# Hybrid block: bidirectional state-space mixing, pooling branch, squared-ReLU MLP, adaptive norms

A Trainium2 kernel in Tile, and a series of changes to it. Each change is traced through the code, then its result is given.

The kernel processes 1024 tokens in two blocks of 512, with features on the 128 partitions in eight groups. Many weights come in pieces listed in `order`; `next_piece` loads each, splits it into a high and a low float32r part, and `mm3` forms three matmuls per product in PSUM. The mixer combines decayed state-space outputs with box-pooling features, and the MLP uses a seven-product matrix scheme in which `s_group` consumes operands while `next_op` and `Refill` prepare the next ones. Intermediate results go through DRAM tiles such as `hid_d`, written from the GpSimd queue and read back from the Sync queue. Tracked tile accesses and the `bufs` slots of each tag order the engines.

## The inputs

The reference program's inputs, by name, type and shape:

~~~text
x: float32 [1, 1024, 1024]
c: float32 [1, 1024]
ctx: float32 [1, 256, 1024]
c_ctx: float32 [1024]
w_ada: float32 [1, 1024, 6144]
b_ada: float32 [1, 6144]
pre_mix_g: float32 [1, 1024]
post_mix_g: float32 [1, 1024]
pre_mlp_g: float32 [1, 1024]
post_mlp_g: float32 [1, 1024]
w_in: float32 [1, 1024, 3616]
conv_w: float32 [1, 5, 1536]
conv_b: float32 [1, 1536]
dt_bias: float32 [1, 2, 16]
a_log: float32 [1, 2, 16]
d_skip: float32 [1, 16]
ssm_norm_w: float32 [1, 1024]
pool_w: float32 [1, 4, 256, 256]
pool_scale: float32 [1, 1024]
w_out: float32 [1, 2048, 1024]
w_mlp1: float32 [1, 1024, 4096]
w_mlp2: float32 [1, 4096, 1024]
~~~

## The kernel

This version passes the check below. Parts that the changes do not touch are left out, as marked.

~~~python
from contextlib import ExitStack
import numpy as np
import concourse.bass as bass
import concourse.tile as tile
from concourse import mybir
F32 = mybir.dt.float32
F32R = mybir.dt.float32r
AF = mybir.ActivationFunctionType
ALU = mybir.AluOpType
PSUM = bass.MemoryType.PSUM
DRAM = bass.MemoryType.DRAM
P = 128
KT = 8
T = 1024
TB = 512
TC = 256
NB = T // TB
NCL = T // P
NCC = TC // P
H = 16
GW = 64
GR = T // GW
EPS = 1e-6
WINDOWS = (2, 4, 8, 16)
_VEC = {}
_NV = 0
# ... lines 27 to 32 left out
_MATS = ("ident", "U", "L", "SU", "SL", "ones", "c1024", "c512", "sel")
PX, PB, PC, PZ, PU = 0, 8, 10, 12, 20
def hybrid_block(ctx, tc, A):
    nc = tc.nc
    ve, ac, gp, pe, sy = nc.vector, nc.scalar, nc.gpsimd, nc.tensor, nc.sync
    class Pool:
        def __init__(self, stack, name, bufs, width=TB, nsq=4, **kw):
            kw.setdefault("reuse_waits", "tile")
            self.pool = stack.enter_context(tc.tile_pool(name=name, bufs=bufs, **kw))
            self.width, self.nsq = width, nsq
        def tile(self, *a, **kw):
            return self.pool.tile(*a, **kw)
    def new_pool(stack, name, bufs, **kw):
        return Pool(stack, name, bufs, **kw)
    const = ctx.enter_context(tc.tile_pool(name="const", bufs=1))
    dram = ctx.enter_context(tc.tile_pool(name="dram", bufs=1, space=DRAM))
    psd = ctx.enter_context(tc.tile_pool(name="psd", bufs=3, space=PSUM))
    psy = ctx.enter_context(tc.tile_pool(name="psy", bufs=1, space=PSUM))
    psm = ctx.enter_context(tc.tile_pool(name="psm", bufs=2, space=PSUM))
    poolA = ctx.enter_context(tc.tile_pool(name="poolA", bufs=4))
    wp = ctx.enter_context(tc.tile_pool(name="wp", bufs=2))
    def dense_ps(name):
        return psd.tile([P, TB], F32, tag="d", name=name)
    def pair_ps(name):
        return psm.tile([P, 2, TB], F32, tag="m", name=name)
    def misc_ps(name):
        return pair_ps(name)[:, 0]
    def stt(out, in0, s, in1, op0, op1):
        return ve.scalar_tensor_tensor(out=out, in0=in0, scalar=s, in1=in1, op0=op0, op1=op1)
    def stt_acc(out, a, b, total):
        return ve.scalar_tensor_tensor(out=out, in0=a, scalar=1.0, in1=b, op0=ALU.mult, op1=ALU.mult,
                                accum_out=total)
    def tt(out, a, b, op, eng=ve):
        eng.tensor_tensor(out=out, in0=a, in1=b, op=op)
    def act(out, in_, f, bias=0.0, scale=1.0):
        return ac.activation(out=out, in_=in_, func=f, bias=bias, scale=scale)
    def after(ins, prev):
        tc.add_manual_dep(
            ins.ins, prev.ins.name,
            mybir.DependencyInfo(mybir.DependencyClass.NoSync, mybir.DependencyReason.DATA),
            reason="order")
        return ins
    def ln_exp_tables():
        tc.keep_in_program_order(ac.preload_act_table_set("natural_log_exp_and_others"))
    vec = const.tile([P, _NV], F32, name="vec")
    sy.dma_start(vec, A["vec"])
    mats = const.tile([P, len(_MATS), P], F32, name="mats")
    sy.dma_start(mats, A["mats"])
    eps = const.tile([P, 1], F32, name="eps")
# ... lines 82 to 84 left out
    M = {n: mats[:, i, :] for i, n in enumerate(_MATS)}
    def V(name, i=0, n=None):
        a, b = _VEC[name]
        return vec[:, a + i : (b if n is None else a + i + n)]
    def load_raw(src, k=KT):
        raw = wp.tile([P, KT, P], F32, tag="raw", name="raw")
        sy.dma_start(raw[:, :k], src)
        return raw, k
    last_split = [None]
    def split_raw(raw, k=KT):
        hi = wp.tile([P, KT, P], F32R, tag="whi", name="whi")
        last_split[0] = act(hi[:, :k], raw[:, :k], AF.Copy)
        lo = wp.tile([P, KT, P], F32R, tag="wlo", name="wlo")
        tt(lo[:, :k], raw[:, :k], hi[:, :k].bitcast(F32), ALU.subtract)
        return hi, lo
    W = A["w_in"]
    order = [W[PB], W[PB + 1]] + [W[PX + m] for m in range(8)]
    order += [W[PB], W[PB + 1], W[PC], W[PC + 1]]
    for m in range(8):
        order += [W[PX + m], W[PZ + m]]
    units = [("u", 0), ("u", 1), ("u", 2), ("u", 3), ("u", 4), ("o", 0), ("u", 5), ("o", 1), ("u", 6), ("o", 2),
             ("u", 7), ("o", 3), ("o", 4), ("o", 5), ("p", 0), ("o", 6), ("p", 1), ("o", 7), ("p", 2), ("p", 3)]
    for kind, i in units:
        order.append({"u": W[PU + i], "o": A["w_out"][0, i], "p": ("pool", i)}[kind])
    for m in (0, 1, 2, 3, 4, 5, 6, 7, 2, 3, 4, 5, 6, 7):
        order.append(A["w_out"][1, m])
    order += [A["w_mlp1"][m] for m in (0, 4, 1, 5, 2, 6)] * 2
    raws, loaded = [], []
    used = [0]
    def fetch_raw(upto):
        while len(raws) < min(upto, len(order)):
            src = order[len(raws)]
            if isinstance(src, tuple):
                raws.append(load_raw(A["pool_w"][src[1]].rearrange("p m k c -> p (m k) c"), 4))
            else:
                raws.append(load_raw(src))
    def fetch(upto):
        while len(loaded) < min(upto, len(order)):
            fetch_raw(len(loaded) + 1)
            loaded.append(split_raw(*raws[len(loaded)]))
    def next_piece(ahead=1):
        i = used[0]
        used[0] += 1
        fetch(i + 1 + ahead)
        return loaded[i]
    last_mm = [None]
    def mm3(out, w, rhs, k0=0, kn=KT, rk0=0, start=True, stop=True, cols=None):
        whi, wlo = w
        rhi, rlo = rhs
        c = slice(None) if cols is None else cols
        for k in range(kn):
            a, b = whi[:, k0 + k, :], wlo[:, k0 + k, :]
            r, s = rhi[:, rk0 + k, c], rlo[:, rk0 + k, c]
            ins = pe.matmul(out, a, r, start=start and k == 0, stop=False)
            first = ins if k == 0 else first
            pe.matmul(out, a, s, start=False, stop=False)
            last_mm[0] = pe.matmul(out, b, r, start=False, stop=stop and k == kn - 1)
        return first
    def split(src, hi, lo):
        act(hi, src, AF.Copy)
        tt(lo, src, hi.bitcast(F32), ALU.subtract)
    class SumSq:
        def __init__(self, n, nk, name, pool):
            self.pair = pair_ps(name)
            self.ps = self.pair[:, 0]
            self.n, self.nk, self.k, self.q, self.pool = n, nk, 0, [], pool
        def tmp(self):
            return self.pool.tile([P, self.pool.width], F32, tag="sq", name="sq", bufs=self.pool.nsq)[:, : self.n]
        def add(self, src, later=False, sq=None):
            sq = self.tmp() if sq is None else sq
            ins = act(sq, src, AF.Square)
            self.q.append(sq)
            if len(self.q) == 4 and not later:
                self.round()
            return ins
        def round(self):
            mms = [pe.matmul(self.ps[32 * g : 32 * g + 32, : self.n], M["ones"][:, :32], self.q[g],
                             start=self.k == 0, stop=self.k + 4 == self.nk) for g in range(4)]
            self.q = []
            self.k += 4
            return mms[0]
        def rstd(self, comb, r=None):
            n = self.n
            part = self.tmp()
            act(part, self.ps[:, :n], AF.Copy)
            tot = self.pair[:, 1]
            pe.matmul(tot[:, :n], M[comb], part, start=True, stop=True)
            q = self.tmp()
            if r is None:
                r = self.pool.tile([P, self.pool.width], F32, tag="rs_r", name="rs_r", bufs=1)[:, :n]
            act(q, tot[:, :n], AF.Ln, bias=eps)
            self.exp = act(r, q, AF.Exp, scale=-0.5)
            act(q, r, AF.Square)
            stt(q, tot[:, :n], EPS, q, ALU.add, ALU.mult)
            stt(r, q, -3.0, r, ALU.add, ALU.mult)
            return r
    def modulated(src, r, G, sh, hi, lo, pool):
        n = src.shape[-1]
        t = pool.tile([P, pool.width], F32, tag="modt", name="modt", bufs=2)[:, :n]
        stt(t, src, G, r, ALU.mult, ALU.mult)
        act(hi, t, AF.Identity, bias=sh)
        return stt(lo, t, sh, hi.bitcast(F32), ALU.add, ALU.subtract)
    ada1 = const.tile([P, 16, 2], F32, name="ada1")
    G1 = const.tile([P, 8, 2], F32, name="G1")
    ada2 = const.tile([P, 32], F32, name="ada2")
    dtb = const.tile([P, 2, H], F32, name="dtb")
    aneg = const.tile([P, 2, H], F32, name="aneg")
    esR = ctx.enter_context(ExitStack())
    hctx = new_pool(esR, "hctx", 1, side="right")
    hc_hi = hctx.tile([P, KT, TC], F32R, name="hc_hi")
    hc_lo = hctx.tile([P, KT, TC], F32R, name="hc_lo")
# ... lines 196 to 198 left out
    cs = stW.tile([P, 8, 32], F32, name="cs")
# ... lines 200 to 202 left out
    xc = stW.tile([P, KT, TC], F32, name="xc")
    sy.dma_start(xc, A["ctxT"])
    wada = []
    for j in range(4):
        for hf in range(2):
            w = stW.tile([P, 4, TB], F32, tag="wada", name="wada", bufs=4)
# ... lines 209 to 216 left out
    def ada_mm(j):
        ps = dense_ps("adaps")
        for k in range(KT):
            g = k % 4
            last = pe.matmul(ps[32 * g : 32 * g + 32, :], cs[:, k, :], wada[2 * j + k // 4][:, k % 4, :],
                             start=k < 4, stop=k >= 4)
        ada_last.append(last)
        row = stW.tile([P, TB], F32, tag="row", name="row", bufs=2)
        act(row, ps, AF.Copy)
        return row
# ... lines 227 to 250 left out
    def ctx_early(j):
        for i in range(2):
            first = mm3(early[i][:, :TC], loaded[i], hc, k0=2 * j, kn=2, rk0=2 * j, start=j == 0, stop=j == 3)
            if i == 0 and j == 0:
                after(first, ada_last[3])
# ... lines 256 to 264 left out
    for b in range(NB):
        x_t = st0.tile([P, KT, TB], F32, name=f"xb{b}")
# ... lines 267 to 273 left out
    h_hi = [poolA.tile([P, KT, TB], F32R, tag="A", name=f"h_hi{b}") for b in range(NB)]
    h_lo = [poolA.tile([P, KT, TB], F32R, tag="A", name=f"h_lo{b}") for b in range(NB)]
    hb = [(h_hi[b], h_lo[b]) for b in range(NB)]
    last_exp, x_done = [None], [None]
    def x_norm():
        for b in range(NB):
# ... lines 280 to 288 left out
            for k in range(KT):
                x_done[0] = modulated(xb[b][:, k, :], r, G1[:, k, 0:1], ada1[:, k, 0:1], h_hi[b][:, k, :],
                          h_lo[b][:, k, :], st0)
                if k % 2:
                    yield
    def step(g, n=1):
        for _ in range(n):
            next(g, None)
# ... lines 297 to 306 left out
    w_l = ssd.tile([P, 2, NCL, H], F32, name="w_l")
    et_l = ssd.tile([P, NCL, 2, H], F32, name="et_l")
    LH = ssd.tile([P, KT, 2, P], F32R, name="LH")
    RH = [ssd.tile([P, TB], F32R, name=f"RH{i}") for i in range(2)]
    NSL = ssd.tile([P, P], F32R, name="NSL")
    NSU = ssd.tile([P, P], F32R, name="NSU")
    Ir = ssd.tile([P, P], F32R, name="Ir")
    w_c = ssd.tile([P, 2, NCC, H], F32, name="w_c")
    et_c = ssd.tile([P, 2, NCC, H], F32, name="et_c")
    s0_d = dram.tile([KT, P, 2, P], F32, name="s0_d")
    rows_d = dram.tile([H, 2, NCL, P], F32, name="rows_d")
    rh_d = dram.tile([H, 2, 2, NCL, P], F32, name="rh_d")
    lh_d = dram.tile([H, 2, NCL, 4, P], F32, name="lh_d")
    yg_d = dram.tile([KT, P, T], F32, name="yg_d")
    def dt_dense(hl, n, out):
        ps = dense_ps("dt_ps")
        for k in range(KT):
            g = k % 4
            o = ps[32 * g : 32 * g + 32, :n]
            pe.matmul(o, wdt[:, k, :], hl[0][:, k, :].bitcast(F32), start=k < 4, stop=False)
        for k in range(KT):
            g = k % 4
            o = ps[32 * g : 32 * g + 32, :n]
            pe.matmul(o, wdt[:, k, :], hl[1][:, k, :].bitcast(F32), start=False, stop=k >= 4)
        act(out, ps[:, :n], AF.Copy)
    def dt_chain(raws, nch, w_o, et_o, lat, pool):
        nn = nch * H
        sh = [P, 2, nch, H]
        def new(name):
            return pool.tile(sh, F32, name=name, tag=name)
        def fl(t):
            return t.rearrange("p a b c -> p (a b c)")
# ... lines 339 to 366 left out
        if lat:
# ... lines 368 to 373 left out
            rows = pool.tile([P, 2, P], F32, name="rows")
            ldt = pool.tile([P, 2, P], F32, name="ldt")
            act(rows, pa[:, 0, : 2 * P].rearrange("p (a b) -> p a b", a=2), AF.Copy)
            act(ldt, pa[:, 1, : 2 * P].rearrange("p (a b) -> p a b", a=2), AF.Copy)
            rsp = pool.tile([P, 2, 2, P], F32R, name="rsp")
            bsp = pool.tile([P, 2, 4, P], F32R, name="bsp")
# ... lines 380 to 406 left out
    def conv_taps(pad, n, i, out, center=None):
        w0, _ = _VEC["conv_w"]
        def wc(j):
            return vec[:, w0 + i * 5 + j : w0 + i * 5 + j + 1]
        if center is None:
            first = ve.tensor_scalar(out=out, in0=pad[:, 2 : 2 + n], scalar1=wc(2), scalar2=V("conv_b", i, 1),
                                     op0=ALU.mult, op1=ALU.add)
            after(first, x_done[0])
        for j in (0, 1, 3, 4):
            stt(out, pad[:, j : j + n], wc(j), out, ALU.mult, ALU.add)
    def conv_center(ps, i, out):
        w0, _ = _VEC["conv_w"]
        act(out, ps, AF.Identity, bias=V("conv_b", i, 1), scale=vec[:, w0 + i * 5 + 2 : w0 + i * 5 + 3])
# ... lines 420 to 423 left out
    wdt = cp.tile([P, KT, 32], F32, name="wdt")
    sy.dma_start(wdt, A["w_dt"])
    padc = cp.tile([P, 10, TC + 4], F32, name="padc")
    ve.memset(padc[:, :, 0:2], 0.0)
    ve.memset(padc[:, :, TC + 2 : TC + 4], 0.0)
    Bc = cp.tile([P, 2, NCC, P], F32, name="Bc")
# ... lines 430 to 438 left out
    dtr_c = cp.tile([P, TC], F32, name="dtr_c")
# ... lines 440 to 444 left out
    Btok = ssb.tile([P, 2, NCL, P], F32, name="Btok")
    Cf = ssb.tile([P, 2, T], F32, name="Cf")
    CB = ssb.tile([P, 2, NCL, P], F32, name="CB")
    def ctx_work():
        ch = dt_chain(dtr_c, NCC, w_c, et_c, False, cp)
        fs = {}
        def feat(i):
            f = cp.tile([P, TC], F32, tag="cfeat", name="cfeat", bufs=10)
            conv_taps(padc[:, i], TC, (8, 9, 0, 1, 2, 3, 4, 5, 6, 7)[i], f)
            after(act(f, f, AF.Silu), last_exp[0])
            fs[i] = f
        def flip(i):
# ... lines 457 to 464 left out
            xt = cp.tile([P, TC], F32, tag="cxt", name="cxt", bufs=2)
            act(xt, pt[:, :TC], AF.Copy)
            xw = cp.tile([P, 2, NCC, P], F32, tag="cxw", name="cxw", bufs=3)
# ... lines 468 to 475 left out
        def states(i):
# ... lines 477 to 482 left out
            sf = cp.tile([P, 2, P], F32, tag="csf", name="csf", bufs=2)
# ... lines 484 to 505 left out
    def dense_blocks(w, evict, order_=(0, 1)):
        for b in order_:
            ps = dense_ps("dn")
            mm3(ps, w, hb[b])
            evict(b, ps)
    esL = ctx.enter_context(ExitStack())
    lp = new_pool(esL, "lp", 1)
    padl = [lp.tile([P, T + 4], F32, name=f"padl{i}") for i in range(2)]
# ... lines 514 to 516 left out
    Bf = lp.tile([P, 2, T], F32, name="Bf")
    dtr = lp.tile([P, T], F32, name="dtr_l")
    ind = lp.tile([P, TB], F32, name="ind")
# ... lines 520 to 529 left out
    def lat_bc(i, w, blocks, pad):
        out = Bf[:, i] if i < 2 else Cf[:, i - 2]
        def ev(b, ps):
            act(pad[:, 2 + b * TB : 2 + (b + 1) * TB], ps, AF.Copy)
            conv_center(ps, 8 + i, out[:, b * TB : (b + 1) * TB])
        dense_blocks(w, ev, blocks)
    def lat_conv(i, pad):
        out = Bf[:, i] if i < 2 else Cf[:, i - 2]
        conv_taps(pad, T, 8 + i, out, True)
        act(out, out, AF.Silu)
# ... lines 540 to 581 left out
    pad = xp.tile([P, T + 4], F32, name="padx")
    ve.memset(pad[:, 0:2], 0.0)
    ve.memset(pad[:, T + 2 : T + 4], 0.0)
    def xs_tokens(m, f):
        xt = xp2.tile([P, NCL, P], F32, tag="xst", name="xst")
        xw = xp.tile([P, NCL, 2, P], F32, tag="xw", name="xw")
        pt = pair_ps("xT")
        for half in range(2):
            for c in range(4):
                cc = half * 4 + c
                pe.transpose(pt[:, half, c * P : (c + 1) * P], f[:, cc * P : (cc + 1) * P], M["ident"])
            cs_ = slice(half * 4, half * 4 + 4)
            act(xt[:, cs_], pt[:, half].rearrange("p (a b) -> p a b", a=4), AF.Copy)
            for d in range(2):
                tt(
                    xw[:, cs_, d].rearrange("p c (h q) -> p c h q", h=2),
                    xt[:, cs_].rearrange("p c (h q) -> p c h q", h=2),
                    w_l[:, d, cs_, 2 * m : 2 * m + 2].unsqueeze(3).broadcast_to([P, 4, 2, 64]),
                    ALU.mult,
                )
        return xt, xw
    def xs_states(m, xw):
        g = m // 4
        S = xp.tile([P, NCL - 1, 2, P], F32, tag="S", name="S")
        S0 = xp2.tile([P, 2, P], F32, tag="S0", name="S0")
# ... lines 607 to 625 left out
    def state_in(S, d, cc):
        j = cc - 1 if d == 0 else NCL - 2 - cc
        return S[0][:, d] if j < 0 else S[1][:, j, d]
    def load_rows(m, b):
        rh = RH[(2 * m + b) % 2]
        bs = slice(4 * b, 4 * b + 4)
        for l in range(2):
            gp.dma_start(rh[l : P : 32, :], rh_d[2 * m : 2 * m + 2, :, l, bs, :].rearrange("h d c t -> (h d) (c t)"))
        E = xp2.tile([P, 2, TB], F32, tag="E", name="E")
        for hh in range(2):
            sy.dma_start(
                E[hh * 64 : (hh + 1) * 64].rearrange("p d (c t) -> p d c t", t=P),
                rows_d[2 * m + hh : 2 * m + hh + 1, :, bs, :].broadcast_to([64, 2, 4, P]),
            )
        return rh, E
    def decays(m, b, rh, D):
        pa = [pair_ps("arg") for _ in range(2)]
        for d, mask in ((0, NSL), (1, NSU)):
            for hh in range(2):
                pe.matmul(pa[hh][:, d], mask, Ir.unsqueeze(1).broadcast_to([P, 4, P]), start=True, stop=False)
        for hh in range(2):
            for d in range(2):
                g = 32 * (2 * hh + d)
                pe.matmul(pa[hh][:, d], LH[g : g + 18, m, b], rh[g : g + 18, :], start=False, stop=True)
        for hh in range(2):
            act(D[:, hh], pa[hh], AF.Exp)
    def mats_y(m, b, D):
        g = m // 4
        tt(D[:, :, 0], D[:, :, 0], D[:, :, 1], ALU.add)
        for hh in range(2):
            tt(D[:, hh, 0], D[:, hh, 0],
               CB[:, g, 4 * b : 4 * b + 4].rearrange("p c t -> p (c t)"), ALU.mult)
    def off_out(m, b, S, E):
        g = m // 4
        po = pair_ps("off")
        for c in range(4):
            cc = b * 4 + c
            for d in range(2):
                pe.matmul(po[:, d, c * P : (c + 1) * P], state_in(S, d, cc), Cf[:, g, cc * P : (cc + 1) * P],
                          start=True, stop=True)
        tt(E, po, E, ALU.mult)
        tt(E[:, 0], E[:, 0], E[:, 1], ALU.add)
    def y_out(m, b, D, E, xt, xsf, zs):
        yp = psy.tile([P, TB], F32, tag="y", name="y")
        for c in range(4):
            cc = b * 4 + c
            for hh in range(2):
                sl = slice(hh * 64, hh * 64 + 64)
                pe.matmul(yp[sl, c * P : (c + 1) * P], xt[:, cc, sl], D[:, hh, 0, c * P : (c + 1) * P],
                          start=True, stop=True)
        bs = slice(b * TB, (b + 1) * TB)
        stt(xsf[:, bs], xsf[:, bs], V("d_skip", m, 1), yp, ALU.mult, ALU.add)
        tt(xsf[:, bs], xsf[:, bs], E[:, 0], ALU.add)
        tt(zs[:, bs], zs[:, bs], xsf[:, bs], ALU.mult)
        sy.dma_start(yg_d[m][:, bs], zs[:, bs])
    crow = xp.tile([P, 1024], F32, name="crow")
    sy.dma_start(crow, A["c_row"].broadcast_to([P, 1024]))
    act(crow, crow, AF.Silu)
    c_d = dram.tile([1, 1024], F32, name="c_d")
    sy.dma_start(c_d, crow[0:1, :])
    def ada_rest(i, wt, crow):
        sy.dma_start(wt, A["w_ada2"][i])
        return stt_acc(wt, wt, crow, ada2[:, i : i + 1])
    pv = None
    for m in range(9):
# ... lines 691 to 695 left out
        if m < 8:
            w = next_piece()
            f = xp2.tile([P, T], F32, tag="xsf", name="xsf")
            def ev(b, ps):
                act(pad[:, 2 + b * TB : 2 + (b + 1) * TB], ps, AF.Copy)
                conv_center(ps, m, f[:, b * TB : (b + 1) * TB])
            dense_blocks(w, ev, (0,))
        if pv is not None:
            D = xp.tile([P, 2, 2, TB], F32, tag="D", name="D")
# ... lines 705 to 710 left out
        if pv is not None:
# ... lines 712 to 714 left out
            for i in range(2 * q, 2 * q + 2):
                ada_rest(i, xp.tile([P, 1024], F32, tag="wa2", name="wa2"), crow)
        if m < 8:
            act(f, f, AF.Silu)
        if pv is not None:
            D = xp.tile([P, 2, 2, TB], F32, tag="D", name="D")
# ... lines 721 to 723 left out
        if m < 8:
            w = next_piece()
            zs = xp2.tile([P, T], F32, tag="zs", name="zs")
            dense_blocks(w, lambda b, ps: act(zs[:, :TB], ps, AF.Silu), (0,))
            xt, xw = xs_tokens(m, f)
        if pv is not None:
            off_out(q, 1, pS, E1)
        if m < 8:
            dense_blocks(w, lambda b, ps: act(zs[:, TB:], ps, AF.Copy), (1,))
        if pv is not None:
            y_out(q, 1, D, E1, pxt, pf, pzs)
        if m < 8:
            S = xs_states(m, xw)
            pv = (f, zs, xt, S)
    es1.close()
    esS.close()
    ln_exp_tables()
    Gm = const.tile([P, 8], F32, name="Gm")
    G2 = const.tile([P, 8], F32, name="G2")
    Gf = const.tile([P, 8], F32, name="Gf")
    sh2 = ada2[:, 8:16]
    tt(ada2[:, 0:16], ada2[:, 0:16], V("b_ada", 16, 16), ALU.add)
    tt(Gm, ada2[:, 0:8], V("post_mix_g"), ALU.mult)
    esN = ctx.enter_context(ExitStack())
    yq = new_pool(esN, "yq", 1)
    def y_tile(i, name, dt=F32):
        return yq.tile([P, 4, TB], dt, tag=f"y{i}", name=name)
    BG = [(b, g) for b in range(NB) for g in range(2)]
    yn = {}
    d_d = dram.tile([KT, P, T], F32, name="d_d")
    o_d = dram.tile([NB, P, KT, TB], F32, name="o_d")
# ... lines 755 to 762 left out
    edge = up.tile([P, 4, GR + GW], F32, name="edge")
    WM = WINDOWS[-1]
    BOX = GR * GW
# ... lines 766 to 796 left out
    def box_tile(name, l):
        return ux.tile([P, BOX], F32, tag=("ra", "rb")[l % 2], name=name)
    def box_input(gi, w):
# ... lines 800 to 802 left out
        cu_t = cup.tile([P, GR * (GW + WM - 1)], F32, tag="cu", name="cu")
# ... lines 804 to 807 left out
        def ev(b, ps):
            act(cu[:, b * 8 : (b + 1) * 8, h2 : h2 + GW], ps.rearrange("p (a b) -> p a b", b=GW), AF.Copy)
        dense_blocks(w, ev)
        return cu
    def box_diff(gi, m, cu):
# ... lines 813 to 816 left out
        ru_t = up.tile([P, (GR + WM - 1) * GW], F32, tag="ru", name="ru")
# ... lines 818 to 837 left out
        dv = up.tile([P, GR, GW], F32, tag="dv", name="dv")
# ... lines 839 to 856 left out
    def out_ssm(m):
        w = next_piece()
        for b in range(NB):
            ps = dense_ps("mixp")
            mm3(ps, w, yn[b, 0], kn=4, stop=False)
            mm3(ps, w, yn[b, 1], k0=4, kn=4, start=False)
            t = sg.tile([P, TB], F32, tag="sg", name="sg")
            act(t, ps, AF.Copy)
            sy.dma_start(o_d[b][:, m], t)
    def pool_mm(gi):
        w = next_piece()
        for b in range(NB):
            dr = dp.tile([P, 2, TB], F32, tag="dr", name="dr")
            sy.dma_start(dr, d_d[2 * gi : 2 * gi + 2, :, b * TB : (b + 1) * TB].rearrange("k p t -> p k t"))
            dh = dp.tile([P, 2, TB], F32R, tag="dh", name="dh")
            dl = dp.tile([P, 2, TB], F32R, tag="dl", name="dl")
# ... lines 873 to 886 left out
    for kind, i in units:
# ... lines 888 to 902 left out
        else:
            if pm is None:
                esK.close()
                esU.close()
                pm = [(poolA.tile([P, KT, TB], F32R, tag="A", name=f"pm_hi{b}"),
                       poolA.tile([P, KT, TB], F32R, tag="A", name=f"pm_lo{b}")) for b in range(NB)]
                esD = ctx.enter_context(ExitStack())
                dp = new_pool(esD, "dp", 2, side="right")
                crow2 = dp.tile([P, 1024], F32, name="crow2", bufs=1)
                sy.dma_start(crow2, c_d.broadcast_to([P, 1024]))
            pool_mm(i)
            for j in range(16 + 2 * i, 18 + 2 * i):
                ada_rest(j, dp.tile([P, 1024], F32, tag="wa2", name="wa2"), crow2)
# ... lines 916 to 920 left out
    poolB = new_pool(ctx, "poolB", 2)
    t3 = new_pool(ctx, "t3", 1)
    zp = new_pool(ctx, "zp", 1)
    esX = ctx.enter_context(ExitStack())
    wx = new_pool(esX, "wx", 1, side="right")
    x1_d = dram.tile([NB, P, KT, TB], F32, name="x1_d")
    hid_d = [dram.tile([P, 8, 4, TB], F32, name=f"hid_d{c}") for c in range(4)]
    def z_tile(i, name, dt=F32):
        return zp.tile([P, KT, TB], dt, tag="Z" + i, name=name)
    def z_op(i):
        return zp.tile([P, 2, 4, TB], F32R, tag="Z" + i, name="hop")
    def a_op():
        return poolA.tile([P, 2, 4, TB], F32R, tag="A", name="hop")
    def split_op(op, src):
        act(op[:, 0], src, AF.Copy)
        tt(op[:, 1], src, op[:, 0].bitcast(F32), ALU.subtract)
    mix = [z_tile("ab"[b], f"mix{b}") for b in range(NB)]
    for b in range(NB):
        for h0 in (0, 2, 4, 6):
            sy.dma_start(mix[b][:, h0 : h0 + 2], o_d[b][:, h0 : h0 + 2])
    xr = []
    for b in range(NB):
        xr.append(poolB.tile([P, KT, TB], F32, tag="B", name="xr"))
        sy.dma_start(xr[b], A["xT"][b])
    gt = z_tile("c", "gt").rearrange("p (a k) t -> p a (k t)", k=2)
    sy.dma_start(gt[:, 0], c_d.broadcast_to([P, 1024]))
    def ada_load(j):
        sy.dma_start(gt[:, 1 + j % 3], A["w_ada2"][24 + j])
    def ada_sum(j):
        wt = gt[:, 1 + j % 3]
        stt_acc(wt, wt, gt[:, 0], ada2[:, 24 + j : 25 + j])
    mix_ssq = [None, None]
    def out_pool(m, blocks):
        w = next_piece()
        for b in blocks:
            ps = dense_ps("mixp")
            mm3(ps, w, pm[b])
            tt(mix[b][:, m], mix[b][:, m], ps, ALU.add)
    def mix_norm(b):
        ssq = mix_ssq[b]
        r = ssq.rstd("c1024")
        yield
        ssq = SumSq(TB, KT, "xms", t3)
        for half in range(2):
            for k in range(4 * half, 4 * half + 4):
                stt(mix[b][:, k], mix[b][:, k], Gm[:, k : k + 1], r, ALU.mult, ALU.mult)
                tt(mix[b][:, k], mix[b][:, k], xr[b][:, k], ALU.add)
                ssq.add(mix[b][:, k], later=True)
            yield
            ssq.round()
        sy.dma_start(x1_d[b], mix[b])
        r = ssq.rstd("c1024")
        yield
        for k in range(KT):
            stt(xr[b][:, k], mix[b][:, k], G2[:, k : k + 1], r, ALU.mult, ALU.mult)
            act(xr[b][:, k], xr[b][:, k], AF.Identity, bias=sh2[:, k : k + 1])
            if k % 4 == 3 and b == 0:
                hop[b, k // 4] = a_op()
                split_op(hop[b, k // 4], xr[b][:, k - 3 : k + 1])
                yield
        if b:
            hop[1, 0] = z_op("b")
            split_op(hop[1, 0], xr[b][:, 0:4])
            yield
            split_op(hop[1, 1], xr[b][:, 4:8])
    hop = {}
    def step_(g, n=1):
        for _ in range(n):
            if g is not None:
                next(g, None)
    for j in range(2):
        ada_load(j)
    for m in (0, 1):
        out_pool(m, (0, 1))
    mix_ssq[0] = SumSq(TB, KT, "mms", t3)
    for m in range(2, 8):
        out_pool(m, (0,))
        for k in (0, 1) if m == 2 else (m - 1,):
            mix_ssq[0].add(mix[0][:, k])
        ada_sum(m - 2)
        ada_load(m)
    n0 = mix_norm(0)
    mix_ssq[1] = SumSq(TB, KT, "mms", t3)
    for m in range(2, 8):
        out_pool(m, (1,))
        if m == 2:
            mix_ssq[0].add(mix[0][:, 7])
            ada_sum(6)
            ada_sum(7)
        step(n0, (0, 0, 1, 2, 1, 2, 0, 0)[m])
        if m == 6:
            for _ in n0:
                pass
            for k in range(4):
                mix_ssq[1].add(mix[1][:, k], later=True)
    mix_ssq[1].round()
    tt(ada2[:, 24:32], ada2[:, 24:32], V("b_ada", 40, 8), ALU.add)
    tt(Gf, ada2[:, 24:32], V("post_mlp_g"), ALU.mult)
    for k in range(4, KT):
        mix_ssq[1].add(mix[1][:, k])
    ORDER = (1, 2, 6, 5, 7, 3, 4)
    BLK = {1: 0, 2: 1, 3: 2, 5: 3, 6: 4, 7: 5, 4: 6}
    def wload(src):
        rs = []
        for i in range(2):
            if len(wraw) % 2:
                rs.append(wp.tile([P, KT, P], F32, tag="raw", name="raw"))
            else:
                rs.append(wx.tile([P, KT, P], F32, tag="raw2", name="raw2", bufs=2))
            sy.dma_start(rs[i], src[i])
        return rs
    nsplit = [0]
    def wsplit(src):
        i = nsplit[0] % 7
        nsplit[0] += 1
        if i < 3:
            o = wx.tile([P, 2, 4, P], F32R, tag="wx", name="wop", bufs=3)
        else:
            o = wp.tile([P, 2, 4, P], F32R, tag=("whi", "wlo")[(i - 3) % 2], name="wop")
        split_op(o, src)
        return o
    def wgen(i):
        r1, r2 = wraw[i]
        out = wops[i]
        a11, a12, a21, a22 = r1[:, 0:4], r1[:, 4:8], r2[:, 0:4], r2[:, 4:8]
        out[1] = wsplit(a11)
        tt(a21, a11, a21, ALU.subtract)
        s2 = t3.tile([P, 4, P], F32, tag=("s2", "rs_r")[i % 2], name="s2")
# ... lines 1049 to 1071 left out
    def wraw_upto(n):
        while len(wraw) < min(n, len(srcs)):
            wraw.append(wload(srcs[len(wraw)]))
    def next_op():
        if at[0] == len(seq):
            return
        i, p = seq[at[0]]
        at[0] += 1
        if p == 1:
            wraw_upto(i + 1)
            wops[i] = {}
            wg[i] = wgen(i)
        next(wg[i], None)
        if p == 4:
            wraw_upto(i + 3)
    def mm_op(ps, w, h, start):
        for k in range(4):
            a, b_ = w[:, 0, k], w[:, 1, k]
            r, s = h[:, 0, k], h[:, 1, k]
            pe.matmul(ps, a, r, start=start and k == 0, stop=False, skip_group_check=not start)
            pe.matmul(ps, a, s, start=False, stop=False, skip_group_check=not start)
            pe.matmul(ps, b_, r, start=False, stop=k == 3, skip_group_check=not start)
    def s_group(gr, ops, evacs, beside):
        bank = {}
        for i in gr:
            x = dense_ps("sx")
            yw = pair_ps("syw")
            y, v = yw[:, 0], yw[:, 1]
            bank[i] = {1: x, 6: x, 7: x, 4: x, 5: y, 3: y, 2: v}
        for p in ORDER:
            for i, evac in zip(gr, evacs):
                mm_op(bank[i][p], wops[i].pop(p), ops[p], p in (1, 5, 2))
                evac(p, bank[i][p])
                next_op()
                beside(p, i == gr[-1])
    def mm_plain(w, b):
        ps = dense_ps("m1")
        for kh in range(2):
            o = hop[b, kh]
            mm3(ps, w, (o[:, 0], o[:, 1]), k0=4 * kh, kn=4, start=kh == 0, stop=kh == 1)
        return ps
    def relu2(out, ps):
        act(out, ps, AF.Relu)
        act(out, out, AF.Square)
    hd = z_tile("a", "hid0")
    n1 = mix_norm(1)
    hop5 = a_op()
    hop[1, 1] = a_op()
    held = []
    for i in range(6):
        held.append((i, mm_plain(next_piece(), 0)))
        step(n1)
        if i:
            relu2(hd[:, held[0][0]], held[0][1])
            held.pop(0)
    for _ in n1:
        pass
    relu2(hd[:, 5], held[0][1])
    for p in range(3):
        gp.dma_start(hid_d[0][:, 0:2, p], hd[:, 2 * p : 2 * p + 2])
    h0, h1 = xr
    lo4, hi4 = slice(0, 4), slice(4, 8)
    wraw_upto(1)
    next_op()
    def hm_sums():
        tt(h0[:, lo4], h1[:, lo4], h0[:, lo4], ALU.subtract)
        split_op(hop5, h0[:, lo4])
        yield
        tt(h1[:, lo4], h1[:, hi4], h1[:, lo4], ALU.subtract)
        yield
        tt(h1[:, hi4], h1[:, hi4], h0[:, lo4], ALU.subtract)
        yield
        tt(h0[:, hi4], h0[:, hi4], h1[:, hi4], ALU.subtract)
        yield
    hs = hm_sums()
    stg = z_tile("c", "stg")
    def t_sums(b11, b12, b21, b22, t):
        tt(t[:, 0], b12, b11, ALU.subtract)
        tt(t[:, 2], b22, b12, ALU.subtract)
        tt(t[:, 1], b22, t[:, 0], ALU.subtract)
        tt(t[:, 3], b21, t[:, 1], ALU.subtract)
    for p in range(3):
        for i in range(2):
            ps = mm_plain(next_piece(), 1)
            step_(hs)
            relu2(stg[:, (7, 0)[i]], ps)
        if p == 1:
            fetch(len(order))
            wraw_upto(2)
            for _ in range(2):
                next_op()
        t_sums(hd[:, 2 * p], stg[:, 7], hd[:, 2 * p + 1], stg[:, 0], stg[:, 1:5])
        gp.dma_start(hid_d[0][:, 2:7, p], stg[:, 0:5])
    hops = {1: hop[0, 0], 2: hop[0, 1], 3: hop[1, 1], 5: hop5}
    hops[6] = z_op("b")
    split_op(hops[6], h1[:, hi4])
    next_op()
    next_op()
    hops[4] = z_op("c")
    split_op(hops[4], h0[:, hi4])
    hops[7] = z_op("a")
    split_op(hops[7], h1[:, lo4])
    next_op()
    next_op()
    def hidden(c, j, apart):
        st = poolB.tile([P, KT, TB], F32, tag="B", name="stage")
        keep = {}
        def snap(p, ps):
            if p == 1 and apart:
                t = t3.tile([P, TB], F32, tag="sq", name="snap", bufs=4)
            else:
                t = st[:, {1: 0, 6: 7, 5: 2}[p]]
            act(t, ps, AF.Copy)
            return t
        def sq(k):
            act(st[:, k], st[:, k], AF.Relu)
            act(st[:, k], st[:, k], AF.Square)
        def evac(p, ps):
            if p in (1, 6, 5):
                keep[p] = snap(p, ps)
            elif p == 2:
                tt(st[:, 0], keep[1], ps, ALU.add)
                sq(0)
            elif p == 7:
                tt(st[:, 2], keep[5], ps, ALU.add)
                sq(2)
            elif p == 3:
                tt(st[:, 7], keep[6], ps, ALU.add)
                sq(7)
            else:
                relu2(st[:, 1], ps)
        def finish():
            t_sums(st[:, 0], st[:, 7], st[:, 1], st[:, 2], st[:, 3:7])
            n = 8 if c == 3 else 7
            gp.dma_start(hid_d[c][:, 0:n, j], st[:, 0:n])
        return evac, finish
    slots, queue = {}, []
    def op_pieces(o, c, blk):
        for k in range(4):
            s = t3.tile([P, TB], F32, tag="sq", name="hraw", bufs=4)
            sy.dma_start(s, hid_d[c][:, blk, k])
            queue.append((o, k, s))
    def convert(n):
        for o, k, s in queue[:n]:
            act(o[:, 0, k], s, AF.Copy)
            tt(o[:, 1, k], s, o[:, 0, k].bitcast(F32), ALU.subtract)
        del queue[:n]
    class Refill:
        def __init__(self):
            self.ready, self.n, self.todo, self.fresh = [], 0, 0, set()
        def start(self, c):
            assert not (self.ready or queue or self.todo)
            self.c, self.todo = c, 7
        def __call__(self, p, freed):
            if queue:
                convert(2 if self.n % 2 == 0 else 1)
                self.n += 1
            if self.todo and freed:
                self.ready.append(p)
                self.fresh.discard(p)
                self.todo -= 1
            if self.ready and not queue:
                p = self.ready.pop(0)
                o = a_op() if p in (1, 2, 5, 3) else z_op({6: "b", 7: "a", 4: "c"}[p])
                op_pieces(o, self.c, BLK[p])
                slots[p] = o
                self.fresh.add(p)
    refill = Refill()
    done = []
    for gr in groups:
        if gr[0] >= len(S1):
            break
        hid = [hidden(*S1[i], i == 0 or len(gr) == 2 and i == gr[1]) for i in gr]
        first, ends = list(done), [h[1] for h in hid]
        done = ends
        if gr[-1] == len(S1) - 1:
            refill.start(0)
        def beside(p, last):
            if first:
                first.pop(0)()
            if p == 4 and len(ends) == 2:
                ends.pop(0)()
            refill(p, last)
        s_group(gr, hops, [h[0] for h in hid], beside)
    for d in done:
        d()
    acc = [poolB.tile([P, KT, TB], F32, tag="B", name=f"acc{b}") for b in range(NB)]
    def add_up(t, ps, first):
        if first:
            act(t, ps, AF.Copy)
        else:
            tt(t, t, ps, ALU.add)
    def adder(c, o):
        a11, a12, a21, a22 = (acc[b][:, m] for m in (o, o + 4) for b in range(NB))
        def evac(p, ps):
            t = {1: a11, 2: a11, 6: a12, 3: a12, 7: a22, 5: a22, 4: a21}[p]
            add_up(t, ps, c == 0 and p in (1, 6, 5, 4))
        return evac
    class Slots:
        def __getitem__(self, p):
            assert p in refill.fresh and not any(slots[p] is q[0] for q in queue)
            return slots[p]
    for gr in groups:
        if gr[0] < len(S1):
            continue
        c, o = S2[gr[0] - len(S1)]
        if o == 2:
            refill.start(c + 1)
        s_group(gr, Slots(), [adder(*S2[i - len(S1)]) for i in gr], refill)
    esX.close()
    fin = new_pool(ctx, "fin", 1, side="right")
    x1 = [fin.tile([P, KT, TB], F32, tag="x1", name="x1"), None]
    sy.dma_start(x1[0], x1_d[0])
    b12 = z_op("c")
    fops = {(0, 0): slots[1], (0, 1): slots[2], (1, 0): b12, (1, 1): slots[3]}
    wq = [zp.tile([P, 2, 2, KT, P], F32R, tag="Z" + i, name="wq") for i in "ba"]
    MO = (0, 4, 1, 5, 2, 6, 3, 7)
    def final(b, cols):
        n = cols.stop - cols.start
        ssq = SumSq(n, KT, "fms", t3)
        def finished(m):
            ssq.add(acc[b][:, m, cols])
            act(acc[b][:, m, cols], acc[b][:, m, cols], AF.Copy, scale=Gf[:, m : m + 1])
        for i, m in enumerate(MO[4:]):
            w = wq[i // 2][:, i % 2]
            if b == 0:
                raw, _ = load_raw(A["w_mlp2"][3, m])
                act(w[:, 0], raw, AF.Copy)
                tt(w[:, 1], raw, w[:, 0].bitcast(F32), ALU.subtract)
            ps = dense_ps("m2")[:, :n]
            for kh in range(2):
                op = fops[b, kh]
                mm3(ps, (w[:, 0], w[:, 1]), (op[:, 0], op[:, 1]), k0=4 * kh, kn=4, start=kh == 0,
                    stop=kh == 1, cols=cols)
            if i < 2:
                finished(MO[2 * i])
                finished(MO[2 * i + 1])
            tt(acc[b][:, m, cols], acc[b][:, m, cols], ps, ALU.add)
            yield
            if i == 1:
                finished(MO[4])
                finished(MO[5])
            if i > 1:
                finished(m)
        r = ssq.rstd("c1024")
        for h0 in range(0, KT, 2):
            ks = slice(h0, h0 + 2)
            a = acc[b][:, ks, cols]
            tt(a, a, r.unsqueeze(1).broadcast_to([P, 2, n]), ALU.mult)
            tt(a, a, x1[b][:, ks, cols], ALU.add)
            sy.dma_start(A["out"][b][:, ks, cols], a)
            yield
    parts = [final(0, slice(0, TB)), final(1, slice(0, 256)), final(1, slice(256, 512))]
    op_pieces(b12, 3, 7)
    step(parts[0], 1)
    convert(2)
    step(parts[0], 1)
    convert(2)
    step(parts[0], 2)
    x1[1] = poolA.tile([P, KT, TB], F32, tag="A", name="x1")
# ... lines 1332 to 1338 left out
def _pieces(w):
    k, n = w.shape
    return np.ascontiguousarray(w.reshape(k // P, P, n // P, P).transpose(2, 1, 0, 3))
def _cols(v):
    return np.ascontiguousarray(v.reshape(-1, P).T)
# ... lines 1344 to 1393 left out
def kernel(**inputs):
# ... lines 1395 to 1398 left out
    aps = {
        k: nc.dram_tensor("in_" + k, v.shape, mybir.dt.from_np(v.dtype), kind="ExternalInput").ap()
        for k, v in a.items()
    }
    aps["out"] = nc.dram_tensor("out_0", (NB, P, KT, TB), F32, kind="ExternalOutput").ap()
# ... lines 1404 to 1409 left out
~~~

## The check

Each version is built for the chip and then run in the instruction-level simulator with its race detector on. The run must end, and the outputs must be finite and agree with the reference within bounds. A version can fail by a data race (a PSUM bank conflict among them), a semaphore race, a deadlock, NaN or inf, wrong values, a read of memory that it has not written, or a refusal by the build. The simulator fills memory that was never written with NaN and refuses most reads of bytes that still belong to an earlier tile. Tile gives a tile its slot at its first write; tiles of one tag take their slots in the order in which the code first writes them, while other ready work may be reordered; a deadlock over slots is found when the kernel is built.

## Change 1, to the kernel above

~~~diff
--- before.py
+++ after.py
@@ -640,9 +640,11 @@
         return rh, E
     def decays(m, b, rh, D):
         pa = [pair_ps("arg") for _ in range(2)]
+        chain = []
         for d, mask in ((0, NSL), (1, NSU)):
-            for hh in range(2):
-                pe.matmul(pa[hh][:, d], mask, Ir.unsqueeze(1).broadcast_to([P, 4, P]), start=True, stop=False)
+            for hh in (1, 0):
+                chain.append(pe.matmul(pa[hh][:, d], mask, Ir.unsqueeze(1).broadcast_to([P, 4, P]), start=True,
+                                       stop=False))
         for hh in range(2):
             for d in range(2):
                 g = 32 * (2 * hh + d)
~~~

In `decays`, the mask matmuls now run with `hh` in the order 1, 0, and their instructions are collected in a list `chain` that nothing reads. Two things are to be checked: whether `pa[1]` and `pa[0]`, first written in that order, can each obtain a slot of tag `"m"`, and whether each `start=True` matmul still precedes the `start=False` matmul that accumulates into the same bank.

`pair_ps` takes tag `"m"` of `psm`, which has `bufs=2`; a tile is [128, 2, 512] in fp32, two banks. The mask matmuls write `pa[1][:, 0]`, `pa[0][:, 0]`, `pa[1][:, 1]`, `pa[0][:, 1]`, and no other `"m"` tile is first written between the first two. `pa[1]` is built from `NSL`, `NSU`, `Ir`, `LH` and `rh` and read by one `act`. Nothing on that path reads `pa[0]`, and the reverse holds too. Two tiles ask for two slots, and neither needs the other to be released.

Each `pa[hh][:, d]` is 512 fp32 columns, 2 KiB, one bank, so the four groups lie in four banks. The Trainium skill's PSUM page says that a `first_mm` matmul clears bits only in the bank it writes. The `start=False` loop stands after the whole mask loop and writes the same bytes, so the tracked dependency gives each bank one `start=True` matmul and then one accumulating matmul. The `Exp` reads come after both, and the sums are unchanged.

Verdict: it passes the check.

Result: the version passed the check.

## Change 2, to the kernel above

~~~diff
--- before.py
+++ after.py
@@ -1183,9 +1183,14 @@
                 t = st[:, {1: 0, 6: 7, 5: 2}[p]]
             act(t, ps, AF.Copy)
             return t
+        tail = c == 3 and j > 1
+        def store(a, b):
+            gp.dma_start(hid_d[c][:, a:b, j], st[:, a:b])
         def sq(k):
             act(st[:, k], st[:, k], AF.Relu)
             act(st[:, k], st[:, k], AF.Square)
+            if tail:
+                store(k, k + 1)
         def evac(p, ps):
             if p in (1, 6, 5):
                 keep[p] = snap(p, ps)
~~~

When `c == 3 and j > 1`, `sq` now sends each finished row of `st` to `hid_d[c]` with its own DMA, while `finish` keeps its store of rows `0:n`. Two things are to be checked: whether rows 0, 2 and 7 of `st` stay unchanged between the two stores, and whether overlapping writes to `hid_d[3]` are ordered with each other and before the loads in `op_pieces`.

`ORDER` is (1, 2, 6, 5, 7, 3, 4). In `evac`, `sq(0)` runs at p = 2, `sq(2)` at p = 7 and `sq(7)` at p = 3, and each store stands after the `Square` of its row. The snaps into rows 0, 7 and 2 come earlier, at p = 1, 6 and 5. Afterwards p = 4 writes row 1, and `t_sums` writes only `st[:, 3:7]`. Rows 0, 2 and 7 hold the same bytes when `finish` stores rows 0:8.

`hid_d[3]` is a tile of pool `dram`, so its accesses are tracked. The Trainium skill's DMA page states that sharing a queue does not order two DMAs; the overlapping write is a tracked dependency, and it makes the later store wait for the earlier one's semaphore. Chunk 3 is loaded only through `refill.start(c + 1)` in the second group loop and by `op_pieces(b12, 3, 7)`. Both stand after `for d in done:`, which issues the last `finish`, so every load depends on each store whose rows it reads. No tile is added, so slot demand stays the same.

Verdict: it passes the check.

Result: the version passed the check.

## Change 3, to the kernel above

~~~diff
--- before.py
+++ after.py
@@ -106,7 +106,7 @@
              ("u", 7), ("o", 3), ("o", 4), ("o", 5), ("p", 0), ("o", 6), ("p", 1), ("o", 7), ("p", 2), ("p", 3)]
     for kind, i in units:
         order.append({"u": W[PU + i], "o": A["w_out"][0, i], "p": ("pool", i)}[kind])
-    for m in (0, 1, 2, 3, 4, 5, 6, 7, 2, 3, 4, 5, 6, 7):
+    for m in (*range(8), *range(8)):
         order.append(A["w_out"][1, m])
     order += [A["w_mlp1"][m] for m in (0, 4, 1, 5, 2, 6)] * 2
     raws, loaded = [], []
@@ -167,17 +167,36 @@
             n = self.n
             part = self.tmp()
             act(part, self.ps[:, :n], AF.Copy)
-            tot = self.pair[:, 1]
-            pe.matmul(tot[:, :n], M[comb], part, start=True, stop=True)
+            tot = self.pair[:, 1, :n]
+            pe.matmul(tot, M[comb], part, start=True, stop=True)
+            return self.newton(tot, r)
+        def newton(self, tot, r=None):
             q = self.tmp()
             if r is None:
-                r = self.pool.tile([P, self.pool.width], F32, tag="rs_r", name="rs_r", bufs=1)[:, :n]
-            act(q, tot[:, :n], AF.Ln, bias=eps)
+                r = self.pool.tile([P, self.pool.width], F32, tag="rs_r", name="rs_r", bufs=1)[:, : self.n]
+            act(q, tot, AF.Ln, bias=eps)
             self.exp = act(r, q, AF.Exp, scale=-0.5)
             act(q, r, AF.Square)
-            stt(q, tot[:, :n], EPS, q, ALU.add, ALU.mult)
+            stt(q, tot, EPS, q, ALU.add, ALU.mult)
             stt(r, q, -3.0, r, ALU.add, ALU.mult)
             return r
+    class SumSq1(SumSq):
+        def __init__(self, n, name, pool, total=None):
+            super().__init__(n, KT, name, pool)
+            self.total = total
+        def add(self, src, sq=None):
+            if self.total is None:
+                self.total = self.pool.tile([P, TB], F32, tag="s2", name="sqt")[:, : self.n]
+            first = self.k == 0
+            sq = self.total if first else self.tmp() if sq is None else sq
+            act(sq, src, AF.Square, scale=4.0)
+            if not first:
+                tt(self.total, self.total, sq, ALU.add)
+            self.k += 1
+        def rstd(self):
+            tot = self.ps[:, : self.n]
+            pe.matmul(tot, M["c512"], self.total, start=True, stop=True)
+            return self.newton(tot)
     def modulated(src, r, G, sh, hi, lo, pool):
         n = src.shape[-1]
         t = pool.tile([P, pool.width], F32, tag="modt", name="modt", bufs=2)[:, :n]
@@ -1246,6 +1265,7 @@
         done = ends
         if gr[-1] == len(S1) - 1:
             refill.start(0)
+            refill.pause = 3
         def beside(p, last):
             if first:
                 first.pop(0)()
@@ -1288,7 +1308,7 @@
     MO = (0, 4, 1, 5, 2, 6, 3, 7)
     def final(b, cols):
         n = cols.stop - cols.start
-        ssq = SumSq(n, KT, "fms", t3)
+        ssq = SumSq1(n, "fms", t3, fin.tile([P, TB], F32, tag="sqt", name="sqt", bufs=2)[:, :n])
         def finished(m):
             ssq.add(acc[b][:, m, cols])
             act(acc[b][:, m, cols], acc[b][:, m, cols], AF.Copy, scale=Gf[:, m : m + 1])
@@ -1313,7 +1333,7 @@
                 finished(MO[5])
             if i > 1:
                 finished(m)
-        r = ssq.rstd("c1024")
+        r = ssq.rstd()
         for h0 in range(0, KT, 2):
             ks = slice(h0, h0 + 2)
             a = acc[b][:, ks, cols]
~~~

The `w_out[1]` entries in `order` become two full passes over eight pieces, `final` uses a new class `SumSq1` that sums squares on the vector engine, and `refill.pause` is assigned. Two things are to be checked: whether each `next_piece` call in `out_pool` and later receives the piece its `m` requires, and whether `scale=4.0` with `M["c512"]` gives `newton` the mean square over 1024 features.

The new tuple gives `order` sixteen `w_out[1]` entries, pieces 0 to 7 twice. `next_piece` hands out entries by `used[0]` and never sees `m`. `out_pool` is called 14 times: m = 0 and 1 with both blocks, 2 to 7 with block 0, then 2 to 7 with block 1. The first eight calls get pieces 0 to 7. The last six receive 0 to 5, so `tt(mix[b][:, m], mix[b][:, m], ps, ALU.add)` adds another column block's product for b = 1. Pieces 6 and 7 fall to the first two `mm_plain` calls. The remaining ten get `w_mlp1` pieces 0, 4, 1, 5, 2, 6, 0, 4, 1, 5, each two calls late. All of these entries are [128, 8, 128], so nothing refuses them.

`M["ones"][:, :32]` copies each sum to 32 rows, so a mean over n features takes weights of 1/(32n), 1/16384 for n = 512. With `scale=4.0` the squares are 16x², and 16/16384 is 1/1024; if `c512`, whose values are not printed, follows that rule, the norm holds. The output is finite, but the mixer features of tokens 512 to 1023 and the first hidden rows come from wrong weights.

Verdict: it gives wrong values.

Result: the version gave wrong values.

~~~text
output 0 (1, 1024, 1024): relative error 5.209e-01 (under 2e-2 is asked for); farthest at (0, 921, 340): -20.187183380126953 for 68.1387710571289
~~~
